# A change to a kernel

A Trainium2 kernel in raw Bass. Each change is traced through the code before it is run; then its result is given, and at the end why.

## The inputs

From the reference program:

~~~python
D_MODEL = 1024
BATCH = 1
SEQ = 512
DEPTH = 2
DEC_BATCH = 8
DEC_SEQ = 1
PAST_LEN = 1024
PAGE_SIZE = 128
F32 = jnp.float32
HEAD_DIM = 64
POOL_WINDOWS = (2, 4, 8, 16)
POOL_GROUPS = len(POOL_WINDOWS)
POOL_DIM = D_MODEL // 4
POOL_GROUP = POOL_DIM // POOL_GROUPS
POOL_BUF = max(POOL_WINDOWS) - 1
NSA_DIM = D_MODEL - POOL_DIM
NSA_HEADS = NSA_DIM // HEAD_DIM
NSA_KV_HEADS = 4
NSA_REP = NSA_HEADS // NSA_KV_HEADS
KV_DIM = NSA_KV_HEADS * HEAD_DIM
CMP_LEN = 32
CMP_STRIDE = 16
SLC_LEN = 64
SLC_TOP = 16
WINDOW = 512
QBLOCK = 128
IN_DIM_EVEN = POOL_DIM + NSA_DIM + 6 * KV_DIM + 3 * NSA_HEADS
RWKV_HEAD = 64
RWKV_HEADS = D_MODEL // RWKV_HEAD
DECAY_LORA = 64
AAA_LORA = 64
MV_LORA = 32
GATE_LORA = 128
LN_X_EPS = 64e-5
D_FF = 4 * D_MODEL
PLE_DIM = 256
RMS_EPS = 1e-6
N_EVEN = (DEPTH + 1) // 2
N_ODD = DEPTH // 2
NEG_INF = -1e30
SEL_BIG = 1e9
kernel_name = 'pool_nsa_rwkv7_hybrid_step'
~~~

The reference program's inputs, by name, type and shape:

~~~text
x_prompt: float32 [1, 512, 1024]
x_sample: float32 [8, 1, 1024]
cache_k: float32 [1, 80, 128, 2, 4, 64]
cache_v: float32 [1, 80, 128, 2, 4, 64]
page_table: int32 [8, 8]
state_win_k: float32 [1, 8, 512, 4, 64]
state_win_v: float32 [1, 8, 512, 4, 64]
state_pool: float32 [1, 8, 15, 256]
state_shift: float32 [1, 8, 1024]
state_wkv: float32 [1, 8, 16, 64, 64]
p_prompt: float32 [2, 1, 512, 256]
p_sample: float32 [2, 8, 1, 256]
norm_mix: float32 [2, 1024]
norm_mlp: float32 [2, 1024]
norm_ple: float32 [2, 1024]
mlp_w1: float32 [2, 1024, 4096]
mlp_w2: float32 [2, 4096, 1024]
ple_proj: float32 [2, 256, 1024]
ple_gate: float32 [2, 1024, 1024]
even_w_in: float32 [1, 1024, 2596]
even_w_out: float32 [1, 1024, 1024]
pool_w: float32 [1, 4, 64, 64]
pool_scale: float32 [1, 256]
q_gain: float32 [1, 64]
k_gain: float32 [1, 3, 64]
cmp_pe: float32 [1, 2, 32, 64]
cmp_w: float32 [1, 2, 32, 64, 64]
rwkv_mu: float32 [1, 6, 1024]
rwkv_wr: float32 [1, 1024, 1024]
rwkv_wk: float32 [1, 1024, 1024]
rwkv_wv: float32 [1, 1024, 1024]
rwkv_wo: float32 [1, 1024, 1024]
rwkv_w0: float32 [1, 1024]
rwkv_w1: float32 [1, 1024, 64]
rwkv_w2: float32 [1, 64, 1024]
rwkv_a0: float32 [1, 1024]
rwkv_a1: float32 [1, 1024, 64]
rwkv_a2: float32 [1, 64, 1024]
rwkv_v0: float32 [0, 1024]
rwkv_v1: float32 [0, 1024, 32]
rwkv_v2: float32 [0, 32, 1024]
rwkv_g1: float32 [1, 1024, 128]
rwkv_g2: float32 [1, 128, 1024]
rwkv_kk: float32 [1, 1024]
rwkv_ka: float32 [1, 1024]
rwkv_rk: float32 [1, 16, 64]
rwkv_lnw: float32 [1, 1024]
rwkv_lnb: float32 [1, 1024]
~~~

## The kernel

This version passes the check below. Parts that the changes do not touch are left out, as marked.

~~~python
import math
from contextlib import ExitStack
import numpy as np
# ... lines 4 to 9 stand in the diff
AX = mybir.AxisListType
D, SEQ, NS, PAST, PAGE = 1024, 512, 8, 1024, 128
T = SEQ + NS
HT = T // 2
KC = D // 128
# ... lines 15 to 17 left out
WIN = 512
# ... lines 19 to 21 left out
UW = 2048
RING = 4
FF = 4 * D
# ... lines 25 to 29 left out
V_MIX, V_MLP, V_PLE, V_MU = 0, 16, 32, 48
V_W0, V_A0, V_KK, V_KA, V_RK, V_LNW, V_LNB = (96 + 8 * i for i in range(7))
V_PS, V_QG, V_KG = 152, 154, 155
NV = 158
# ... lines 34 to 36 left out
TAIL = 16 + 16 + 4 + 1
U_R = U_T0 + TAIL
U_WO = U_R + 12
# ... lines 40 to 97 left out
def build(nc, a, o):
    with ExitStack() as top:
        sb = lambda ctx, name, shape, dt=F32: ctx.enter_context(nc.sbuf_tensor(name, shape, dt))
        sem = lambda name: top.enter_context(nc.semaphore(name))
        P = top.enter_context(nc.psum_tensor("P", [128, 8, 512], F32))
        h = sb(top, "h", [128, KC, T])
        vec = sb(top, "vec", [128, NV])
        ring = sb(top, "ring", [128, RING, UW])
# ... lines 106 to 108 left out
        rstd = sb(top, "rstd", [128, T])
        fixed_in = sem("fixed_in")
# ... lines 111 to 116 stand in the diff
        ssum_ready = sem("ssum_ready")
        rvar_ready = sem("rvar_ready")
        rstd_ready = sem("rstd_ready")
# ... lines 120 to 126 stand in the diff
                self.eng, self.sem, self.key = eng, s, key
                state.setdefault(key, 0)
# ... lines 129 to 132 left out
        halves = lambda ap: ap.rearrange("p (a b) -> p a b", a=2)
        def stream_weights(sp, upto):
# ... lines 135 to 141 stand in the diff
            first = state["tile"]
            n = first
            for g in range(0, len(units), per_group):
                n += 2 * times
                for u in units[g:g + per_group]:
# ... lines 147 to 181 stand in the diff
                for hf in range(2):
# ... lines 183 to 189 stand in the diff
            dve.wait_ge(rstd_ready, i + 1)
# ... lines 191 to 207 stand in the diff
                n2 = n1 + 1
# ... lines 209 to 261 stand in the diff
                Z = sb(c0, "Z", [128, 20, T])
                gates = sb(c0, "gates", [128, NQ + 1, 3 * HEADS])
                Vt = sb(c0, "Vt", [128, 2, NQ, 256])
# ... lines 265 to 267 left out
                KB = lambda b, gp: 8 + 2 * b + gp
                project_in(xn, Z, gates)
                pool_and_values(xn, Z, Vt, Vn)
                with ExitStack() as c1:
                    VCt = sb(c1, "VCt", [64, NS, 256])
                    compress_and_score(xn, Z, KCb, VCt, VCp, KB)
                    sample_attention(xn, gates, Vn, VCt)
# ... lines 275 to 297 stand in the diff
                zsq_ready = sem("zsq_ready")
                zss_ready = sem("zss_ready")
# ... lines 300 to 302 left out
                units = list(range(U_IN, U_IN + 10))
                first = plan(units)
                i = state["norm"]
                state["norm"] += 1
# ... lines 307 to 313 stand in the diff
                        stream_weights(sp, U_IN + 10 + RING)
# ... lines 315 to 322 stand in the diff
                            n = 128 if t < NQ else NS
                            for k in range(KC):
                                mm = pe.matmul(P[0:n, 0, t * 36:t * 36 + 36], xn[:, k, t * 128:t * 128 + n],
                                               wgl[:, k, :], start=k == 0, stop=k == KC - 1)
                        mm.then_inc(logits_ready, 1)
                        for j in range(len(normed)):
# ... lines 329 to 331 left out
                            for hf in range(2):
                                mm = pe.matmul(P[:, 4 + 2 * (j % 2) + hf, 0:HT], headones[:, :],
                                               zsq[:, j % 2, hf * HT:(hf + 1) * HT], start=True, stop=True)
                            mm.then_inc(zss_ready, 1)
# ... lines 336 to 342 stand in the diff
                        act.wait_ge(logits_ready, 1)
                        act.activation(gates[:, 0:NQ, :], P[:, 0, 0:NQ * 36].rearrange("p (t c) -> p t c", t=NQ),
                                       ACT.Sigmoid)
                        step(act.activation(gates[0:NS, NQ, :], P[0:NS, 0, NQ * 36:NQ * 36 + 36], ACT.Sigmoid))
                        act.wait_ge(tile_free, last)
# ... lines 348 to 353 left out
                                act.activation(zsq[:, j % 2, :], Z[:, normed[j], :], ACT.Square)\
                                   .then_inc(zsq_ready, 1)
# ... lines 356 to 362 stand in the diff
                                                   P[:, 4 + 2 * (j % 2):6 + 2 * (j % 2), 0:HT],
                                                   1.0 / HD, EPS, ALU.mult, ALU.add))
                            dve.reciprocal(zr[:, j % 2, :], zr[:, j % 2, :]).then_inc(zvar_ready, 1)
                            dve.wait_ge(zroot_ready, j + 1)
                            col = V_QG if j < 6 else V_KG + 1 + (j - 6) // 2
                            step(dve.scalar_tensor_tensor(out=Z[:, c, :], in0=Z[:, c, :], scalar=vec[:, col:col + 1],
                                                          in1=zr[:, j % 2, :], op0=ALU.mult, op1=ALU.mult))
        def pool_and_values(mix, Z, Vt, Vn):
            with ExitStack() as ctx:
# ... lines 372 to 386 left out
                landed = state["stage"]
                state["stores"] += 48
                W = (2, 4, 8, 16)
                with nc.Block(no_gpsimd_drain=True) as block:
                    @block.sync
                    def _(sp):
                        sp.dma_start(inv[:, :, :], a["invcnt"]).then_inc(stage_in, 16)
                        sp.dma_start(past[:, :, :, :], a["state_pool"]).then_inc(stage_in, 16)
                        sp.dma_start(pw[:, :, :], a["pool_w"]).then_inc(stage_in, 16)
                        sp.dma_start(o["kv"], Z[:, 8:20, :]).then_inc(stores, 16)
                        sp.dma_start(o["pool_p"], Z[:, 0:2, SEQ - 15:SEQ]).then_inc(stores, 16)
                        sp.wait_ge(rows_ready, 1)
                        sp.dma_start(o["pool_s"], newpast[:, :, :, :]).then_inc(stores, 16)
                        sp.wait_ge(stores, state["stores"])
                    @block.tensor
                    def _(pe):
# ... lines 403 to 414 left out
                        pe.wait_ge(stage_in, landed)
# ... lines 416 to 422 left out
                    def _(act):
                        for b in range(2):
                            for gp in range(2):
                                act.wait_ge(turned, 2 * b + gp + 1)
                                act.activation(Vt[:, b, :, gp * 128:(gp + 1) * 128],
                                               P[:, 2 * b + gp, :].rearrange("p (t d) -> p t d", t=NQ),
                                               ACT.Copy).then_inc(vcopied, 1)
                        act.wait_ge(turned, 5)
                        act.activation(Vn[:, :, :], P[0:NS, 4, :].rearrange("p (b d) -> p b d", b=2),
                                       ACT.Copy).then_inc(vcopied, 1)
                    @block.vector
                    def _(dve):
# ... lines 435 to 441 left out
                        src = ext
                        for gi, w in enumerate(W):
                            dst = (wa, wb)[gi % 2]
# ... lines 445 to 449 left out
                            src = dst
# ... lines 451 to 463 left out
        def compress_and_score(mix, Z, KCb, VCt, VCp, KB):
            with ExitStack() as ctx:
# ... lines 466 to 492 left out
                landed = state["stage"]
# ... lines 494 to 499 left out
                with nc.Block(no_gpsimd_drain=True) as block:
# ... lines 501 to 526 left out
                    def _(pe):
# ... lines 528 to 534 left out
                        for s in range(NS + 1):
# ... lines 536 to 544 left out
                            for kv, buf in ((0, kcmp), (1, vcmp)):
# ... lines 546 to 548 left out
                                for l in range(CL):
                                    rows = slice(l, l + CS * (nc_ - 1) + 1, CS)
                                    src = buf[:, s % 2, :, rows] if s < NS else Z[:, KB(kv, 0):KB(kv, 0) + 2, rows]
# ... lines 552 to 629 left out
        def sample_attention(mix, gates, Vn, VCt):
            with ExitStack() as ctx:
                S = sb(ctx, "S", [128, NCOL])
# ... lines 633 to 780 left out
        def prompt_attention(mix, Z, gates, Vt, VCp, KCb, KB):
            with ExitStack() as ctx:
# ... lines 783 to 788 left out
                S = sb(ctx, "S_", [128, 3, 2, 512])
# ... lines 790 to 807 left out
                landed = state["stage"]
# ... lines 809 to 812 left out
                with nc.Block(no_gpsimd_drain=True) as block:
                    @block.sync
                    def _(sp):
                        sp.dma_start(cbias[:, :, :, :], a["cmpbias"]).then_inc(stage_in, 16)
                        sp.dma_start(cok[:, :, :, :], a["cmpok"]).then_inc(stage_in, 16)
                        sp.dma_start(dist[:, :], a["dist"]).then_inc(stage_in, 16)
                    @block.tensor
                    def _(pe):
# ... lines 821 to 860 left out
                        def values(u):
# ... lines 862 to 870 left out
                            first = True
                            for b in range(2):
                                for t in range(i + 1):
                                    pe.matmul(out, Vt[:, b, t, d], PT[:, u % 2, b, t * 128:t * 128 + 128],
                                              start=first, stop=False)
                                    first = False
# ... lines 877 to 886 left out
                    def _(act):
# ... lines 888 to 892 left out
                        for u in range(NUN + 2):
# ... lines 894 to 901 left out
                            if u >= 2:
# ... lines 903 to 907 left out
                                act.activation(PT[:, v % 2, :, 0:n], P[:, 4:6, 0:n], ACT.Copy).then_inc(t_copied, 1)
                    @block.vector
                    def _(dve):
                        step = Chain(dve, dve_step, "dve")
                        dve.wait_ge(stage_in, landed)
# ... lines 913 to 921 left out
                        dve.tensor_tensor(rows, rows, wide(mx), ALU.subtract).then_inc(cmx_ready, 1)
# ... lines 923 to 934 left out
                        def copy_out(pair):
                            dve.wait_ge(o_done, 8 * (pair + 1))
                            dve.tensor_copy(mix[:, 2 + pair, 0:SEQ], P[:, 6 + pair % 2, :]).then_inc(o_copied, 1)
                        for u in range(NUN + 1):
# ... lines 939 to 953 left out
                            if u >= 1:
# ... lines 955 to 958 left out
                                sums = st[:, v % 3, 2:4]
# ... lines 960 to 967 left out
                            if u >= 10 and (u - 10) % 8 == 0:
                                copy_out((u - 10) // 8)
# ... lines 970 to 1002 stand in the diff
                state["stage"] += 64
                landed = state["stage"]
                state["stores"] += 16
# ... lines 1006 to 1018 stand in the diff
                        for j in range(3):
                            w, _, n, _ = ORDER[j][1]
# ... lines 1021 to 1041 stand in the diff
                                   .then_inc(tile_free, 1)
                    @block.vector
                    def _(dve):
                        step = Chain(dve, dve_step, "dve")
                        norm_dve(dve, step, i, xn, V_MIX + KC)
                        dve.wait_ge(xn_ready, (i + 1) * KC)
                        dve.wait_ge(stage_in, landed)
# ... lines 1049 to 1066 stand in the diff
                a2 = sb(ctx, "a2", [64, D])
                sq = sb(ctx, "sq2", [128, 2, T])
                lo_done = sem("lo_done")
# ... lines 1070 to 1075 left out
                landed = state["stage"]
                with nc.Block(no_gpsimd_drain=True) as block:
                    @block.sync
                    def _(sp):
                        sp.dma_start(w2[:, :], a["rwkv_w2"]).then_inc(stage_in, 16)
                        sp.dma_start(a2[:, :], a["rwkv_a2"]).then_inc(stage_in, 16)
                    @block.tensor
                    def _(pe):
                        pe.wait_ge(stage_in, landed)
# ... lines 1085 to 1102 left out
                    def _(act):
                        for n in range(2 * KC):
                            dst, col = ((L, V_W0), (A, V_A0))[n // KC]
                            m = n % KC
                            act.wait_ge(lo_done, n + 1)
                            act.activation(halves(dst[:, m, :]), P[:, 2 * (n % 2):2 * (n % 2) + 2, 0:HT], ACT.Sigmoid,
                                           bias=vec[:, col + m:col + m + 1]).then_inc(lo_free, 1)
                        for m in range(KC):
                            act.wait_ge(kk_ss, m + 1)
                            act.activation(halves(sq[:, m % 2, :]), P[:, 4 + 2 * (m % 2):6 + 2 * (m % 2), 0:HT],
                                           ACT.Sqrt).then_inc(kk_root, 1)
                    @block.vector
                    def _(dve):
                        step = Chain(dve, dve_step, "dve")
                        def square(m):
                            c = V_KK + m
                            step(dve.tensor_scalar(N_[:, m, :], K[:, m, :], vec[:, c:c + 1], None, ALU.mult))
                            dve.tensor_tensor(sq[:, m % 2, :], N_[:, m, :], N_[:, m, :], ALU.mult).then_inc(kk_sq, 1)
# ... lines 1121 to 1140 left out
        def chunks(R, K, V, L, A, N_):
            with ExitStack() as ctx:
# ... lines 1143 to 1163 left out
                S = sb(ctx, "S1", [128, KC, CH])
# ... lines 1165 to 1170 left out
                landed = state["stage"]
# ... lines 1172 to 1176 left out
                    def _(sp):
                        for dst, src in ((tri[:, :], "tri"), (level[:, :, :], "level"), (ident2[:, :], "ident2"),
                                         (restart[:, :, :], "restart")):
                            sp.dma_start(dst, a[src]).then_inc(stage_in, 16)
                        sp.wait_ge(x_ready, NCH + 1)
                        sp.dma_start(o["wkv_p"], X[:, :, :]).then_inc(stores, 16)
                        sp.wait_ge(stores, state["stores"])
# ... lines 1184 to 1419 left out
        def sample_state(R, K, V, L, A, N_):
            with ExitStack() as ctx:
                ident2 = sb(ctx, "ident3", [128, 64])
                S = sb(ctx, "Ss", [128, NS, KC, HD])
# ... lines 1424 to 1432 left out
                landed = state["stage"]
# ... lines 1434 to 1437 left out
                    def _(sp):
                        sp.dma_start(ident2[:, :], a["ident2"]).then_inc(stage_in, 16)
                        sp.dma_start(S[:, :, :, :], a["state_wkv"]).then_inc(stage_in, 16)
                        stream_weights(sp, U_WO + RING)
                        sp.wait_ge(out_ready, 1)
                        sp.dma_start(o["wkv_s"], S[:, :, :, :]).then_inc(stores, 16)
                        sp.wait_ge(stores, state["stores"])
                    @block.tensor
                    def _(pe):
                        for v in range(VECS):
                            for s in range(NS):
                                n = NS * v + s
                                pe.wait_ge(dg_ready, n + 1)
                                if v:
                                    pe.wait_ge(spread_read, n - NS + 1)
                                pe.matmul(P[:, s, :], headones[:, :], dg[:, s, :, :].rearrange("p n j -> p (n j)"),
                                          start=True, stop=True).then_inc(spread, 1)
                    @block.scalar
                    def _(act):
                        act.activation(L[:, :, SEQ:T], L[:, :, SEQ:T], ACT.Exp).then_inc(dec_ready, 1)
# ... lines 1458 to 1496 left out
        def output(R, K, V, O, B, tg):
            with ExitStack() as ctx:
# ... lines 1499 to 1503 left out
                n_read = sem("n_read")
# ... lines 1505 to 1507 left out
                landed = state["stage"]
                with nc.Block(no_gpsimd_drain=True) as block:
                    @block.sync
                    def _(sp):
                        sp.dma_start(g2[:, :], a["rwkv_g2"]).then_inc(stage_in, 16)
                    @block.tensor
                    def _(pe):
                        pe.wait_ge(stage_in, landed)
                        for m in range(KC):
                            if m:
                                pe.wait_ge(n_read, m)
# ... lines 1519 to 1529 left out
                    def _(act):
                        for m in range(KC):
                            act.wait_ge(n_var, m + 1)
                            act.activation(rs[:, :], rs[:, :], ACT.Sqrt).then_inc(n_root, 1)
                    @block.vector
                    def _(dve):
                        step = Chain(dve, dve_step, "dve")
                        sums = lambda j: P[:, 2 * j:2 * j + 2, 0:HT]
                        col = lambda c, m: vec[:, c + m:c + m + 1]
                        for m in range(KC):
                            x = O[:, m, :]
                            step(dve.tensor_tensor(q[:, 1, :], R[:, m, :], K[:, m, :], ALU.mult))
                            dve.tensor_scalar(q[:, 1, :], q[:, 1, :], col(V_RK, m), None, ALU.mult).then_inc(n_ready, 1)
# ... lines 1543 to 1550 left out
                            dve.wait_ge(n_root, m + 1)
                            step(dve.scalar_tensor_tensor(out=x, in0=x, scalar=col(V_LNW, m), in1=rs[:, :],
# ... lines 1553 to 1561 stand in the diff
                sp.dma_start(h[:, :, :], a["x"]).then_inc(fixed_in, 16)
                sp.dma_start(vec[:, :], a["vec"]).then_inc(fixed_in, 16)
                sp.dma_start(ones[:, :], a["ones"]).then_inc(fixed_in, 16)
                sp.dma_start(ident[:, :], a["ident"]).then_inc(fixed_in, 16)
                sp.dma_start(headones[:, :], a["headones"]).then_inc(fixed_in, 16)
                stream_weights(sp, RING)
                sp.wait_ge(fixed_in, 80)
# ... lines 1569 to 1572 left out
        with nc.Block(no_gpsimd_drain=True) as block:
            @block.sync
            def _(sp):
                sp.dma_start(o["y"], h[:, :, :]).then_inc(stores, 16)
                state["stores"] += 16
                sp.wait_ge(stores, state["stores"])
def kernel(**inputs):
# ... lines 1580 to 1582 left out
    fm = lambda v: np.ascontiguousarray(v.reshape(v.shape[0], -1, 128).transpose(2, 1, 0))
    cols = lambda v: v.reshape(-1, 128).T
# ... lines 1585 to 1591 stand in the diff
    w_in = x["even_w_in"][0]
    wq = w_in[:, 256:1024].reshape(D, HEADS, HD)[:, order].reshape(D, 768)
    w_big = np.concatenate([w_in[:, :256], wq, w_in[:, 1024:2560]], 1)
    w_out = x["even_w_out"][0]
    w_out = np.concatenate([w_out[:256], w_out[256:].reshape(HEADS, HD, D)[order].reshape(768, D)], 0)
    units = [unit_in(w_big), unit_in(w_out)]
# ... lines 1598 to 1604 stand in the diff
    vec = np.concatenate(
        [cols(x["norm_mix"]), cols(x["norm_mlp"]), cols(x["norm_ple"]), cols(x["rwkv_mu"])]
# ... lines 1607 to 1617 left out
    ws = x["state_win_v"][0].reshape(NS, WIN // 128, 128, 256).transpose(0, 2, 1, 3)
# ... lines 1619 to 1671 left out
~~~

## The check

Each version is built for the chip and then run in the instruction-level simulator with its race detector on. The run must end, and the outputs must be finite and agree with the reference within bounds. A version can fail by a data race, a semaphore race, a deadlock, NaN or inf, wrong values, a read of memory that it has not written, or a refusal by the build. The simulator fills memory that was never written with NaN and refuses most reads of bytes that still belong to an earlier tile. The race detector takes semaphore waits and drains, with what follows from them, as order. Queue order serves between TensorE's matmuls and transposes, except in the row-tile case below; on another engine it does not order a compute instruction's write after an earlier compute instruction's read, whatever the distance. It also counts as data races, when nothing orders them, two engines on one PSUM bank and 32-partition quadrant, reads included; two matmuls from different row tiles of one tiling mode into one bank and quadrant; and two Pool instructions in which different Q7 cores both read or both write the same 16 partitions, the cores being counted from each operand's start partition. A wait on an engine's compute instruction covers its earlier compute instructions. Most reads of SBUF or PSUM bytes last written under another tensor's name are refused, padding included.

## Change 1, to the kernel above

~~~diff
--- before.py
+++ after.py
@@ -4,6 +4,7 @@
 import concourse.bass as bass
 from concourse import mybir
 F32 = mybir.dt.float32
+F32R = mybir.dt.float32r
 I32 = mybir.dt.int32
 ALU = mybir.AluOpType
 ACT = mybir.ActivationFunctionType
@@ -111,6 +112,10 @@
         stage_in = sem("stage_in")
         weight_in = [sem(f"weight_in{i}") for i in range(RING)]
         stores = sem("stores")
+        whead_ready = sem("whead_ready")
+        wsplit_ready = sem("wsplit_ready")
+        xhead_ready = sem("xhead_ready")
+        xsplit_ready = sem("xsplit_ready")
         tile_done = sem("tile_done")
         tile_free = sem("tile_free")
         sq_ready = sem("sq_ready")
@@ -120,7 +125,7 @@
         xn_ready = sem("xn_ready")
         dve_step = sem("dve_step")
         act_step = sem("act_step")
-        state = {"unit": 0, "tile": 0, "norm": 0, "stage": 0, "stores": 0}
+        state = {"split": 0, "unit": 0, "tile": 0, "norm": 0, "stage": 0, "stores": 0}
         last_tile_of = {}
         class Chain:
             def __init__(self, eng, s, key):
@@ -135,7 +140,7 @@
             upto = min(upto, NU)
             for u in range(state["unit"], upto):
                 if u >= RING:
-                    sp.wait_ge(tile_done, last_tile_of[u - RING])
+                    sp.wait_ge(wsplit_ready, u - RING + 1)
                 sp.dma_start(ring[:, u % RING, :], a["weights"][u]).then_inc(weight_in[u % RING], 16)
             state["unit"] = max(upto, state["unit"])
         def plan(units, per_group=1, times=1):
@@ -147,35 +152,60 @@
                     last_tile_of[u] = n
             state["tile"] = n
             return first
-        def dense(pe, first, units, rhs, nk=KC, cols=256, per_group=1, times=1, chunk_ready=None):
+        def dense(pe, first, units, ws, x, nk=KC, cols=256, per_group=1, times=1, chunk_ready=None):
+            xh, xl = x
             n = first
             for g in range(0, len(units), per_group):
                 for rep in range(times):
-                    if n - first >= 4 or n >= 4:
+                    if n >= 4:
                         pe.wait_ge(tile_free, n - 2)
                     for i, u in enumerate(units[g:g + per_group]):
-                        pe.wait_ge(weight_in[u % RING], 16 * (u // RING + 1))
+                        pe.wait_ge(wsplit_ready, u + 1)
                         for m in range(2):
                             for k in range(nk):
-                                if chunk_ready and m == 0:
+                                if chunk_ready and m == 0 and rep == 0:
                                     chunk_ready(i * nk + k)
-                                w = ring[:, u % RING, k * cols + (2 * rep + m) * 128:k * cols + (2 * rep + m + 1) * 128]
-                                for hf in range(2):
-                                    mm = pe.matmul(P[:, n // 2 % 2 * 4 + 2 * m + hf, 0:HT], w,
-                                                   rhs(i * nk + k)[:, hf * HT:(hf + 1) * HT],
-                                                   start=i == 0 and k == 0,
-                                                   stop=i == per_group - 1 and k == nk - 1)
+                                c = slice(k * cols + (2 * rep + m) * 128, k * cols + (2 * rep + m + 1) * 128)
+                                wh, wl = ws[:, u % 2, 0, c], ws[:, u % 2, 1, c]
+                                first_k, last_k = i == 0 and k == 0, i == per_group - 1 and k == nk - 1
+                                for w, xs in ((wh, xh), (wh, xl), (wl, xh)):
+                                    for hf in range(2):
+                                        mm = pe.matmul(P[:, n // 2 % 2 * 4 + 2 * m + hf, 0:HT], w,
+                                                       xs[:, i * nk + k, hf * HT:(hf + 1) * HT],
+                                                       start=first_k and w is wh and xs is xh,
+                                                       stop=last_k and w is wl)
                             if i == per_group - 1:
                                 mm.then_inc(tile_done, 1)
                     n += 2
+        def split_weights(pool, units, ws):
+            for j, u in enumerate(units):
+                pool.wait_ge(weight_in[u % RING], 16 * (u // RING + 1))
+                if j >= 2:
+                    pool.wait_ge(tile_done, last_tile_of[u - 2])
+                pool.tensor_copy(ws[:, u % 2, 0, :], ring[:, u % RING, :]).then_inc(whead_ready, 1)
+                pool.wait_ge(whead_ready, u + 1)
+                pool.tensor_tensor(ws[:, u % 2, 1, :], ring[:, u % RING, :], ws[:, u % 2, 0, :].bitcast(F32),
+                                   ALU.subtract).then_inc(wsplit_ready, 1)
+        def take_splits(n):
+            state["split"] += n
+            return state["split"] - n
+        def split_head(act, src, dst):
+            act.activation(dst, src, ACT.Copy).then_inc(xhead_ready, 1)
+        def split_rest(dve, n, src, xh, dst):
+            dve.wait_ge(xhead_ready, n + 1)
+            dve.tensor_tensor(dst, src, xh.bitcast(F32), ALU.subtract).then_inc(xsplit_ready, 1)
         def tile(n):
             b = n // 2 % 2 * 4 + n % 2 * 2
             return P[:, b:b + 2, 0:HT]
-        def norm_act(act, i, dst):
+        def norm_act(act, i, dst, halves_of=None):
             for k in range(KC):
                 act.activation(dst[:, k, :], h[:, k, :], ACT.Square).then_inc(sq_ready, 1)
             act.wait_ge(rvar_ready, i + 1)
             act.activation(rstd[:, :], rstd[:, :], ACT.Sqrt).then_inc(rstd_ready, 1)
+            if halves_of:
+                for k in range(KC):
+                    act.wait_ge(xn_ready, i * KC + k + 1)
+                    split_head(act, dst[:, k, :], halves_of[0][:, k, :])
         def norm_pe(pe, i, dst):
             for k in range(KC):
                 pe.wait_ge(sq_ready, i * KC + k + 1)
@@ -183,7 +213,7 @@
                     mm = pe.matmul(P[:, 6 + hf, 0:HT], ones[:, :], dst[:, k, hf * HT:(hf + 1) * HT],
                                    start=k == 0, stop=k == KC - 1)
             mm.then_inc(ssum_ready, 1)
-        def norm_dve(dve, step, i, dst, col):
+        def norm_dve(dve, step, i, dst, col, halves_of=None, n=0):
             dve.wait_ge(ssum_ready, i + 1)
             step(dve.tensor_scalar(halves(rstd[:, :]), P[:, 6:8, 0:HT], 1.0 / D, EPS, ALU.mult, ALU.add))
             dve.reciprocal(rstd[:, :], rstd[:, :]).then_inc(rvar_ready, 1)
@@ -191,17 +221,29 @@
             for k in range(KC):
                 dve.scalar_tensor_tensor(out=dst[:, k, :], in0=h[:, k, :], scalar=vec[:, col + k:col + k + 1],
                                          in1=rstd[:, :], op0=ALU.mult, op1=ALU.mult).then_inc(xn_ready, 1)
+                if halves_of and k >= 2:
+                    split_rest(dve, n + k - 2, dst[:, k - 2, :], halves_of[0][:, k - 2, :], halves_of[1][:, k - 2, :])
+            for k in range(KC - 2, KC):
+                if halves_of:
+                    split_rest(dve, n + k, dst[:, k, :], halves_of[0][:, k, :], halves_of[1][:, k, :])
         def tail(layer, u0):
+            HC = FF // 128 // 2
             with ExitStack() as ctx:
-                u = sb(ctx, f"u{layer}", [128, KC, T])
-                hid = sb(ctx, f"hid{layer}", [128, FF // 128, T])
-                pl = sb(ctx, f"pl{layer}", [128, 2, T])
-                hid_ready = sem(f"hid_ready{layer}")
+                ws = sb(ctx, f"ws_t{layer}", [128, 2, 2, UW], F32R)
+                u = [sb(ctx, f"u{n}{layer}", [128, KC, T], F32R) for n in "hl"]
+                hid = [sb(ctx, f"hid{n}{layer}", [128, HC, T], F32R) for n in "hl"]
+                full = sb(ctx, f"full{layer}", [128, KC, T])
+                act_ = sb(ctx, f"act{layer}", [128, 2, T])
+                sqr = sb(ctx, f"sqr{layer}", [128, 2, T])
+                pl, pls = full[:, 0:2, :], [x[:, 0:2, :] for x in hid]
+                sq_done = sem(f"hid_squared{layer}")
                 block = ctx.enter_context(nc.Block(no_gpsimd_drain=True))
-                up, down = list(range(u0, u0 + 16)), list(range(u0 + 16, u0 + 32))
+                halves_ = []
+                for b in range(2):
+                    up = list(range(u0 + 16 * b, u0 + 16 * b + 8))
+                    down = list(range(u0 + 16 * b + 8, u0 + 16 * b + 16))
+                    halves_.append((up, plan(up), down, plan(down, per_group=2)))
                 gate, proj = list(range(u0 + 32, u0 + 36)), [u0 + 36]
-                t_up = plan(up)
-                t_down = plan(down, per_group=4)
                 t_gate = plan(gate)
                 t_proj = plan(proj, times=4)
                 n1 = state["norm"]
@@ -209,53 +251,85 @@
                 state["norm"] += 2
                 state["stage"] += 16
                 landed = state["stage"]
+                x_1 = take_splits(KC)
+                x_hid = [take_splits(HC) for _ in range(2)]
+                x_pl = take_splits(2)
+                x_2 = take_splits(KC)
+                ready = lambda pe, n: (lambda k: pe.wait_ge(xsplit_ready, n + k + 1))
                 @block.sync
                 def _(sp):
-                    sp.dma_start(pl[:, :, :], a["p"][layer]).then_inc(stage_in, 16)
+                    stream_weights(sp, u0 + 16)
+                    sp.wait_ge(xsplit_ready, x_1 + KC)
+                    sp.dma_start(pl, a["p"][layer]).then_inc(stage_in, 16)
                     stream_weights(sp, u0 + TAIL + RING)
+                @block.gpsimd
+                def _(pool):
+                    split_weights(pool, range(u0, u0 + TAIL), ws)
                 @block.tensor
                 def _(pe):
-                    norm_pe(pe, n1, u)
-                    dense(pe, t_up, up, lambda k: u[:, k, :],
-                          chunk_ready=lambda k: pe.wait_ge(xn_ready, n1 * KC + k + 1))
-                    dense(pe, t_down, down, lambda k: hid[:, k, :], per_group=4,
-                          chunk_ready=lambda k: pe.wait_ge(hid_ready, k + 1))
+                    norm_pe(pe, n1, full)
+                    for b, (up, t_up, down, t_down) in enumerate(halves_):
+                        dense(pe, t_up, up, ws, u, chunk_ready=ready(pe, x_1))
+                        dense(pe, t_down, down, ws, hid, per_group=2, chunk_ready=ready(pe, x_hid[b]))
                     pe.wait_ge(tile_free, t_gate)
-                    norm_pe(pe, n2, u)
-                    dense(pe, t_gate, gate, lambda k: u[:, k, :],
-                          chunk_ready=lambda k: pe.wait_ge(xn_ready, n2 * KC + k + 1))
-                    pe.wait_ge(stage_in, landed)
-                    dense(pe, t_proj, proj, lambda k: pl[:, k, :], nk=2, cols=D, times=4)
+                    norm_pe(pe, n2, full)
+                    dense(pe, t_gate, gate, ws, u, chunk_ready=ready(pe, x_2))
+                    dense(pe, t_proj, proj, ws, pls, nk=2, cols=D, times=4, chunk_ready=ready(pe, x_pl))
                 @block.scalar
                 def _(act):
-                    norm_act(act, n1, u)
-                    for m in range(FF // 128):
-                        act.wait_ge(tile_done, t_up + m + 1)
-                        act.activation(halves(hid[:, m, :]), tile(t_up + m), ACT.Relu).then_inc(tile_free, 1)
+                    norm_act(act, n1, full, u)
+                    for b, (up, t_up, down, t_down) in enumerate(halves_):
+                        for m in range(HC + 1):
+                            if m < HC:
+                                if m >= 2 or b:
+                                    act.wait_ge(sq_done, HC * b + m - 1)
+                                act.wait_ge(tile_done, t_up + m + 1)
+                                act.activation(halves(act_[:, m % 2, :]), tile(t_up + m), ACT.Relu)\
+                                   .then_inc(tile_free, 1)
+                            if m:
+                                act.wait_ge(sq_done, HC * b + m)
+                                split_head(act, sqr[:, (m - 1) % 2, :], hid[0][:, m - 1, :])
+                        if b == 0:
+                            act.wait_ge(tile_done, t_down + KC)
+                    act.wait_ge(stage_in, landed)
                     act.wait_ge(tile_free, t_gate)
-                    norm_act(act, n2, u)
+                    for k in range(2):
+                        split_head(act, pl[:, k, :], pls[0][:, k, :])
+                    act.wait_ge(xsplit_ready, x_pl + 2)
+                    norm_act(act, n2, full, u)
+                    act.wait_ge(xsplit_ready, x_2 + KC)
                     for m in range(KC):
                         act.wait_ge(tile_done, t_gate + m + 1)
-                        act.activation(halves(hid[:, m, :]), tile(t_gate + m), ACT.Sigmoid).then_inc(tile_free, 1)
+                        act.activation(halves(full[:, m, :]), tile(t_gate + m), ACT.Sigmoid).then_inc(tile_free, 1)
                 @block.vector
                 def _(dve):
                     step = Chain(dve, dve_step, "dve")
-                    norm_dve(dve, step, n1, u, V_MLP + KC * layer)
-                    for m in range(FF // 128):
-                        dve.wait_ge(tile_free, t_up + m + 1)
-                        dve.tensor_tensor(hid[:, m, :], hid[:, m, :], hid[:, m, :], ALU.mult).then_inc(hid_ready, 1)
-                    for m in range(KC):
-                        dve.wait_ge(tile_done, t_down + m + 1)
-                        hv = halves(h[:, m, :])
-                        dve.tensor_tensor(hv, hv, tile(t_down + m), ALU.add).then_inc(tile_free, 1)
-                    norm_dve(dve, step, n2, u, V_PLE + KC * layer)
+                    norm_dve(dve, step, n1, full, V_MLP + KC * layer, u, x_1)
+                    for b, (up, t_up, down, t_down) in enumerate(halves_):
+                        for m in range(HC + 2):
+                            if m < HC:
+                                dve.wait_ge(tile_free, t_up + m + 1)
+                                if m >= 2:
+                                    dve.wait_ge(xsplit_ready, x_hid[b] + m - 1)
+                                dve.tensor_tensor(sqr[:, m % 2, :], act_[:, m % 2, :], act_[:, m % 2, :], ALU.mult)\
+                                   .then_inc(sq_done, 1)
+                            if m >= 1 and m <= HC:
+                                split_rest(dve, x_hid[b] + m - 1, sqr[:, (m - 1) % 2, :], hid[0][:, m - 1, :],
+                                           hid[1][:, m - 1, :])
+                        for m in range(KC):
+                            dve.wait_ge(tile_done, t_down + m + 1)
+                            hv = halves(h[:, m, :])
+                            dve.tensor_tensor(hv, hv, tile(t_down + m), ALU.add).then_inc(tile_free, 1)
+                    for k in range(2):
+                        split_rest(dve, x_pl + k, pl[:, k, :], pls[0][:, k, :], pls[1][:, k, :])
+                    norm_dve(dve, step, n2, full, V_PLE + KC * layer, u, x_2)
                     dve.wait_ge(tile_free, t_proj)
                     for m in range(KC):
                         dve.wait_ge(tile_done, t_proj + m + 1)
-                        gv = halves(hid[:, m, :])
+                        gv = halves(full[:, m, :])
                         dve.tensor_tensor(gv, gv, tile(t_proj + m), ALU.mult).then_inc(tile_free, 1)
                         dve.wait_ge(tile_free, t_proj + m + 1)
-                        step(dve.tensor_tensor(h[:, m, :], h[:, m, :], hid[:, m, :], ALU.add))
+                        step(dve.tensor_tensor(h[:, m, :], h[:, m, :], full[:, m, :], ALU.add))
         def layer0():
             with ExitStack() as c0:
                 xn = sb(c0, "xn0", [128, KC, T])
@@ -275,23 +349,38 @@
                 prompt_attention(xn, Z, gates, Vt, VCp, KCb, KB)
                 add_product(xn, list(range(U_OUT, U_OUT + 4)), "w_out")
         def add_product(x, units, name):
-            first = plan(units)
-            with nc.Block(no_gpsimd_drain=True) as block:
-                @block.sync
-                def _(sp):
-                    stream_weights(sp, units[-1] + 1 + RING)
-                @block.tensor
-                def _(pe):
-                    dense(pe, first, units, lambda k: x[:, k, :])
-                @block.vector
-                def _(dve):
-                    for m in range(KC):
-                        dve.wait_ge(tile_done, first + m + 1)
-                        hv = halves(h[:, m, :])
-                        dve.tensor_tensor(hv, hv, tile(first + m), ALU.add).then_inc(tile_free, 1)
+            with ExitStack() as ctx:
+                ws = sb(ctx, "ws_" + name, [128, 2, 2, UW], F32R)
+                xs = [sb(ctx, f"x{n}_{name}", [128, KC, T], F32R) for n in "hl"]
+                first = plan(units)
+                x0 = take_splits(KC)
+                with nc.Block(no_gpsimd_drain=True) as block:
+                    @block.sync
+                    def _(sp):
+                        stream_weights(sp, units[-1] + 1 + RING)
+                    @block.gpsimd
+                    def _(pool):
+                        split_weights(pool, units, ws)
+                    @block.tensor
+                    def _(pe):
+                        dense(pe, first, units, ws, xs, chunk_ready=lambda k: pe.wait_ge(xsplit_ready, x0 + k + 1))
+                    @block.scalar
+                    def _(act):
+                        for k in range(KC):
+                            split_head(act, x[:, k, :], xs[0][:, k, :])
+                    @block.vector
+                    def _(dve):
+                        for k in range(KC):
+                            split_rest(dve, x0 + k, x[:, k, :], xs[0][:, k, :], xs[1][:, k, :])
+                        for m in range(KC):
+                            dve.wait_ge(tile_done, first + m + 1)
+                            hv = halves(h[:, m, :])
+                            dve.tensor_tensor(hv, hv, tile(first + m), ALU.add).then_inc(tile_free, 1)
         def project_in(xn, Z, gates):
             with ExitStack() as ctx:
                 wgl = sb(ctx, "wgl", [128, KC, 3 * HEADS])
+                ws = sb(ctx, "ws_in", [128, 2, 2, UW], F32R)
+                xs = [sb(ctx, f"x{n}_in", [128, KC, T], F32R) for n in "hl"]
                 zsq = sb(ctx, "zsq", [128, 2, T])
                 zr = sb(ctx, "zr", [128, 2, T])
                 logits_ready = sem("logits_ready")
@@ -307,7 +396,11 @@
                 state["stage"] += 16
                 landed = state["stage"]
                 last = first + 20
+                x0 = take_splits(KC)
                 with nc.Block(no_gpsimd_drain=True) as block:
+                    @block.gpsimd
+                    def _(pool):
+                        split_weights(pool, units, ws)
                     @block.sync
                     def _(sp):
                         sp.dma_start(wgl[:, :, :], a["wgl"]).then_inc(stage_in, 16)
@@ -315,8 +408,7 @@
                     @block.tensor
                     def _(pe):
                         norm_pe(pe, i, xn)
-                        dense(pe, first, units, lambda k: xn[:, k, :],
-                              chunk_ready=lambda k: pe.wait_ge(xn_ready, i * KC + k + 1))
+                        dense(pe, first, units, ws, xs, chunk_ready=lambda k: pe.wait_ge(xsplit_ready, x0 + k + 1))
                         pe.wait_ge(stage_in, landed)
                         pe.wait_ge(tile_free, last)
                         for t in range(NQ + 1):
@@ -336,7 +428,7 @@
                     @block.scalar
                     def _(act):
                         step = Chain(act, act_step, "act")
-                        norm_act(act, i, xn)
+                        norm_act(act, i, xn, xs)
                         for m in range(20):
                             act.wait_ge(tile_done, first + m + 1)
                             act.activation(halves(Z[:, m, :]), tile(first + m), ACT.Copy).then_inc(tile_free, 1)
@@ -356,7 +448,7 @@
                     @block.vector
                     def _(dve):
                         step = Chain(dve, dve_step, "dve")
-                        norm_dve(dve, step, i, xn, V_MIX)
+                        norm_dve(dve, step, i, xn, V_MIX, xs, x0)
                         for j, c in enumerate(normed):
                             dve.wait_ge(zss_ready, j + 1)
                             step(dve.tensor_scalar(halves(zr[:, j % 2, :]),
@@ -970,33 +1062,39 @@
                         copy_out(NUN // 8 - 1)
         def layer1():
             with ExitStack() as c0:
-                R, K, V = (sb(c0, n, [128, KC, T]) for n in ("R", "K", "V"))
-                tg = sb(c0, "tg", [128, T])
-                tw = sb(c0, "tw", [64, T])
-                ta = sb(c0, "ta", [64, T])
-                mix_and_project(R, K, V, tw, ta, tg)
-                L = sb(c0, "L", [128, KC, T])
-                A = sb(c0, "A", [128, KC, T])
-                N_ = sb(c0, "N_", [128, KC, T])
-                rates(R, K, L, A, N_, tw, ta)
-                chunks(R, K, V, L, A, N_)
-                sample_state(R, K, V, L, A, N_)
-                output(R, K, V, L, A, tg)
+                R = sb(c0, "R", [128, KC, T])
+                with ExitStack() as c1:
+                    K, V = (sb(c1, n, [128, KC, T]) for n in ("K", "V"))
+                    tg = sb(c1, "tg", [128, T])
+                    tw = sb(c1, "tw", [64, T])
+                    ta = sb(c1, "ta", [64, T])
+                    mix_and_project(R, K, V, tw, ta, tg)
+                    L = sb(c1, "L", [128, KC, T])
+                    A = sb(c1, "A", [128, KC, T])
+                    N_ = sb(c1, "N_", [128, KC, T])
+                    rates(R, K, L, A, N_, tw, ta)
+                    chunks(R, K, V, L, A, N_)
+                    sample_state(R, K, V, L, A, N_)
+                    output(R, K, V, L, A, tg)
+                add_product(R, list(range(U_WO, U_WO + 4)), "wo")
         def mix_and_project(R, K, V, tw, ta, tg):
             with ExitStack() as ctx:
                 xn = sb(ctx, "xn1", [128, KC, T])
                 xx = sb(ctx, "xx", [128, KC, T])
-                xm = sb(ctx, "xm", [128, KC, T])
-                prev = sb(ctx, "prev", [128, KC, NS])
-                lw = sb(ctx, "lw", [128, KC, 64])
-                la = sb(ctx, "la", [128, KC, 64])
-                lg = sb(ctx, "lg", [128, KC, 128])
+                xf = V[:, 5:7, :]
+                xm = [sb(ctx, "xm" + n, [128, KC, T], F32R) for n in "hl"]
+                ws = sb(ctx, "ws_mix", [128, 2, 2, UW], F32R)
+                lw = [V[:, 0, k * 64:k * 64 + 64] for k in range(KC)]
+                la = [V[:, 1, k * 64:k * 64 + 64] for k in range(KC)]
+                lg = [V[:, 2 + k // 4, k % 4 * 128:k % 4 * 128 + 128] for k in range(KC)]
+                prev = V[:, 4, 0:KC * NS].rearrange("p (k s) -> p k s", k=KC)
                 mixed = sem("mixed")
-                low_done = sem("low_done")
                 low_free = sem("low_free")
+                low_used = sem("low_used")
                 normed = sem("normed")
                 ORDER = ((1, (lw, tw, 64, ACT.Tanh)), (4, (la, ta, 64, ACT.Copy)), (5, (lg, tg, 128, ACT.Sigmoid)),
                          (0, R), (2, K), (3, V))
+                x0 = take_splits(3 * KC)
                 firsts = [plan(list(range(U_R + 4 * j, U_R + 4 * j + 4))) for j in range(3)]
                 i = state["norm"]
                 state["norm"] += 1
@@ -1006,13 +1104,19 @@
                 with nc.Block(no_gpsimd_drain=True) as block:
                     @block.sync
                     def _(sp):
-                        for dst, src in ((prev, "state_shift"), (lw, "rwkv_w1"), (la, "rwkv_a1"), (lg, "rwkv_g1")):
-                            sp.dma_start(dst[:, :, :], a[src]).then_inc(stage_in, 16)
+                        for dst, src in ((prev, a["state_shift"]),
+                                         (V[:, 0, 0:512], a["rwkv_w1"].rearrange("p k c -> p (k c)")),
+                                         (V[:, 1, 0:512], a["rwkv_a1"].rearrange("p k c -> p (k c)")),
+                                         (V[:, 2:4, 0:512], a["rwkv_g1"].rearrange("p (b k) c -> p b (k c)", b=2))):
+                            sp.dma_start(dst, src).then_inc(stage_in, 16)
                         stream_weights(sp, U_WO)
                         sp.wait_ge(normed, 1)
                         sp.dma_start(o["shift"], xn[:, :, SEQ - 1:T]).then_inc(stores, 16)
                         stream_weights(sp, U_WO + 1)
                         sp.wait_ge(stores, state["stores"])
+                    @block.gpsimd
+                    def _(pool):
+                        split_weights(pool, range(U_R, U_WO), ws)
                     @block.tensor
                     def _(pe):
                         norm_pe(pe, i, xn)
@@ -1021,21 +1125,27 @@
                             for k in range(KC):
                                 pe.wait_ge(mixed, j * KC + k + 1)
                                 for hf in range(2):
-                                    mm = pe.matmul(P[0:n, 2 * j + hf, 0:HT], w[:, k, :],
-                                                   xm[:, k, hf * HT:(hf + 1) * HT], start=k == 0, stop=k == KC - 1)
-                            mm.then_inc(low_done, 1)
+                                    mm = pe.matmul(P[0:n, 2 * j + hf, 0:HT], w[k],
+                                                   xf[:, k % 2, hf * HT:(hf + 1) * HT], start=k == 0,
+                                                   stop=k == KC - 1)
+                                mm.then_inc(low_used, 1)
                         pe.wait_ge(low_free, 3)
                         for j in range(3):
-                            dense(pe, firsts[j], list(range(U_R + 4 * j, U_R + 4 * j + 4)), lambda k: xm[:, k, :],
-                                  chunk_ready=lambda k, j=j: pe.wait_ge(mixed, (3 + j) * KC + k + 1))
+                            dense(pe, firsts[j], list(range(U_R + 4 * j, U_R + 4 * j + 4)), ws, xm,
+                                  chunk_ready=lambda k, j=j: pe.wait_ge(xsplit_ready, x0 + j * KC + k + 1))
                     @block.scalar
                     def _(act):
                         norm_act(act, i, xn)
                         for j in range(3):
                             _, dst, n, f = ORDER[j][1]
-                            act.wait_ge(low_done, j + 1)
+                            act.wait_ge(low_used, KC * (j + 1))
                             act.activation(halves(dst[0:n, :]), P[0:n, 2 * j:2 * j + 2, 0:HT], f).then_inc(low_free, 1)
                         for j, dst in enumerate((R, K, V)):
+                            for k in range(KC):
+                                act.wait_ge(mixed, (3 + j) * KC + k + 1)
+                                if k == 0 and j:
+                                    act.wait_ge(tile_done, firsts[j])
+                                split_head(act, xf[:, k % 2, :], xm[0][:, k, :])
                             for m in range(KC):
                                 act.wait_ge(tile_done, firsts[j] + m + 1)
                                 act.activation(halves(dst[:, m, :]), tile(firsts[j] + m), ACT.Copy)\
@@ -1049,18 +1159,21 @@
                         dve.tensor_tensor(xx[:, :, 1:SEQ], xn[:, :, 0:SEQ - 1], xn[:, :, 1:SEQ], ALU.subtract)\
                            .then_inc(normed, 1)
                         dve.tensor_scalar(xx[:, :, 0:1], xn[:, :, 0:1], -1.0, None, ALU.mult)
-                        step(dve.tensor_tensor(xx[:, :, SEQ:T], prev[:, :, :], xn[:, :, SEQ:T], ALU.subtract))
+                        step(dve.tensor_tensor(xx[:, :, SEQ:T], prev, xn[:, :, SEQ:T], ALU.subtract))
                         dve.wait_ge(normed, 1)
                         for j, (mu, _) in enumerate(ORDER):
-                            if 1 <= j <= 3:
-                                dve.wait_ge(low_done, j)
-                            elif j > 3:
-                                dve.wait_ge(tile_done, firsts[j - 4] + KC)
                             for k in range(KC):
+                                n = j * KC + k
+                                if 2 <= n < 3 * KC + 2:
+                                    dve.wait_ge(low_used, n - 1)
                                 c = V_MU + KC * mu + k
-                                dve.scalar_tensor_tensor(out=xm[:, k, :], in0=xx[:, k, :], scalar=vec[:, c:c + 1],
+                                dve.scalar_tensor_tensor(out=xf[:, k % 2, :], in0=xx[:, k, :], scalar=vec[:, c:c + 1],
                                                          in1=xn[:, k, :], op0=ALU.mult, op1=ALU.add)\
                                    .then_inc(mixed, 1)
+                                if j >= 3:
+                                    if k == 0 and j > 3:
+                                        dve.wait_ge(tile_done, firsts[j - 3])
+                                    split_rest(dve, x0 + n - 3 * KC, xf[:, k % 2, :], xm[0][:, k, :], xm[1][:, k, :])
         def rates(R, K, L, A, N_, tw, ta):
             with ExitStack() as ctx:
                 w2 = sb(ctx, "w2", [64, D])
@@ -1553,9 +1666,8 @@
                                                           op0=ALU.mult, op1=ALU.mult))
                             step(dve.scalar_tensor_tensor(out=x, in0=x, scalar=col(V_LNB, m), in1=q[:, 1, :],
                                                           op0=ALU.add, op1=ALU.add))
-                            dve.tensor_tensor(halves(x), halves(x), sums(2), ALU.mult).then_inc(n_read, 1)
+                            dve.tensor_tensor(halves(R[:, m, :]), halves(x), sums(2), ALU.mult).then_inc(n_read, 1)
                             dve.wait_ge(n_read, m + 1)
-                add_product(O, list(range(U_WO, U_WO + 4)), "wo")
         with nc.Block(no_gpsimd_drain=True) as block:
             @block.sync
             def _(sp):
@@ -1585,7 +1697,7 @@
     def unit_in(w):
         return w.reshape(KC, 128, -1, 256).transpose(2, 1, 0, 3).reshape(-1, 128, UW)
     def unit_down(w):
-        return w.reshape(4, KC, 128, 4, 256).transpose(3, 0, 2, 1, 4).reshape(-1, 128, UW)
+        return w.reshape(2, 2, KC, 128, 4, 256).transpose(0, 4, 1, 3, 2, 5).reshape(2, 8, 128, UW)
     def unit_ple(w):
         return w.reshape(2, 128, D).transpose(1, 0, 2).reshape(1, 128, UW)
     order = [(2 * gp + g2) * REP + r for gp in range(2) for r in range(REP) for g2 in range(2)]
@@ -1598,7 +1710,8 @@
     for l in range(2):
         if l == 1:
             units += [unit_in(x[n][0]) for n in ("rwkv_wr", "rwkv_wk", "rwkv_wv", "rwkv_wo")]
-        units += [unit_in(x["mlp_w1"][l]), unit_down(x["mlp_w2"][l]), unit_in(x["ple_gate"][l]),
+        up, down = unit_in(x["mlp_w1"][l]).reshape(2, 8, 128, UW), unit_down(x["mlp_w2"][l])
+        units += [up[0], down[0], up[1], down[1], unit_in(x["ple_gate"][l]),
                   unit_ple(x["ple_proj"][l])]
     kg = x["k_gain"][0]
     two = lambda v: np.concatenate([v, v])[:, None]
~~~

### Trace

1. Hunks in order.
   - F32R is added, with four semaphores: whead_ready, wsplit_ready, xhead_ready, xsplit_ready. The state gains "split".
   - stream_weights waits on wsplit_ready instead of tile_done.
   - dense issues three F32R products per k into the same banks, `n // 2 % 2 * 4 + 2 * m + hf`.
   - split_weights (Pool), split_head (ACT) and split_rest (DVE) are new. norm_act and norm_dve gain splits.
   - tail gets ws, u, hid, full, act_, sqr and sq_done. The MLP runs in two halves, up, down, up, down.
   - add_product and project_in get ws and xs.
   - layer1 scopes R outside K and V. mix_and_project puts lw, la, lg, prev and xf inside V and uses low_used.
   - output writes R. unit_down and the unit order change on the host.

2. Host order. w2 is viewed as (b, i, k, p, g, c) and transposed to (b, g, i, p, k, c), giving 8 units per half as 4 groups of 2. dense with per_group=2 indexes `i * nk + k` from 0 to 15, and HC = 16. up[b] has 8 units, hence 16 tiles. The orders agree.

3. Weight splits. For unit u the Pool waits weight_in, copies the head, waits `whead_ready, u + 1`, then subtracts. Does the head copy of u overwrite slot u % 2 while it is being read? It follows `pool.wait_ge(tile_done, last_tile_of[u - 2])`. PE reached that count only after `wsplit_ready` u-1, so both PE's reads and the Pool's own read are covered. Down unit i=0 of group g needs group g-1 finished, and that group's two units are already split, so no cycle arises. The ring refill waits `wsplit_ready, u - RING + 1`. In the tail of layer 0 the last refill, u0+TAIL+3, needs u0+TAIL splits, all made by the end of that block. Both Pool operands start at partition 0. PE waits for each block's last split, so the missing Pool drain leaves nothing open.

4. Matmul flags. The first of (wh,xh), (wh,xl), (wl,xh) starts at i=0, k=0. The last stops at the final i and k. Each (m, hf) pair has its own bank, so no start clears another open group. Both operands are F32R, produced by writes with F32R outputs, and 260 columns fit a bank. The Trainium skill states nothing against these operands.

5. Space in the tail, per partition. ws 32768, u 33280, hid 66560, full 16640, act_ 4160 and sqr 4160 make 157568. At the top h 16640, vec 632, ring 32768 and rstd 2080 make 52120. The declarations of ones, ident and headones are left out; at 512 each they add 1536, for 211224 in all. The Trainium skill's SBUF page gives 224 − 16 = 208 KiB, which is 212992. It fits by about 1,600 bytes.
   In mix: R, K, V 49920; tg, tw, ta 6240; xn, xx 33280; xm 33280; ws 32768. With the top that is 209144, which fits.

6. mix_and_project. xf slot k%2 at n=2 waits low_used 1, and at n=25 waits 24, the final count. At n=26, does stt overwrite xf before split_rest 24 has read it? split_rest 25 waited for ACT's head 25, which waited `mixed` 26. That increment's instruction follows split_rest 24 on DVE, so the wait covers it. ACT writes V only after tile_done of the third product, which needs every xsplit. xm is rewritten after `tile_done, firsts[j]` on ACT and `firsts[j - 3]` on DVE (j=4 gives firsts[1], the end of R). This closes.

7. Output and add_product. R[:, m] was last read by a `step`-chained multiply earlier in the same trip, so writing R is ordered. R outlives c1, and add_product reads it under its own name after a block end.

8. Tail buffers. act_[m%2] at m=2 waits sq_done 1. At b=1, m=0 it waits 15, which is square 14 from the same slot. sqr at m=2 waits xsplit x_hid+1, which is split_rest 0. hid is rewritten in half 1 after `act.wait_ge(tile_done, t_down + KC)`, when PE has read it. pl lands in full after xsplit x_1+8, when both splitters have read it. ACT squares into full only after xsplit x_pl+2. These close.

9. Counter tile_free in the tail, which both ACT (up, gate) and DVE (down, proj) increment. Are the handovers ordered?
   - up to down: DVE has waited `tile_free, t_up + m + 1` for every m, so its increments follow ACT's.
   - down to gate: `act.wait_ge(tile_free, t_gate)` orders it.
   - gate to proj: `dve.wait_ge(tile_free, t_proj)` orders it.
   - down of half 0 to up of half 1 is new. ACT waits only `tile_done, t_down + KC`, a PE count, which says nothing about DVE's last additions.

10. Numbers for that handover, with T = t_up of half 1. Down tiles 6 and 7 are numbers T-2 and T-1, and their releases by DVE bring tile_free to T.
    - PE at n=T waits `tile_free, n - 2` = T-2, so releases of down 6 and 7 may be outstanding. Its x waits concern x_1 splits, long met.
    - PE finishes T and T+1. ACT at m=0 waits sq_done 15 and at m=1 waits 16, both squares from half 0. It runs two Relus and increments tile_free twice.
    - Its first wait on anything DVE does after the down additions is `sq_done` 17, after both of those increments.
    - PE at n=T+2 waits tile_free >= T. The value T-2 plus ACT's two increments meets it, and so does T-2 plus DVE's two.

    Does another path order DVE's last two increments before ACT's? The Pool depends on tile_done only, and SP on wsplit_ready and an old xsplit value. No path exists. The wait can be met by different increments.

11. Consequence. Pair T+2 has the same bank half as T-2, since they differ by 4. PE could write the banks DVE is still reading in `dve.tensor_tensor(hv, hv, tile(t_down + m), ALU.add)`, a PSUM hazard as well. In time DVE's two short additions probably finish during PE's 96 matmuls per pair, so values would likely be right. The ordering is still missing, and the check demands it.

12. Weighing. Steps 2 to 8 close. The fault is the tile_free handover in tail layer 0: increments by DVE and ACT are unordered while PE waits on their sum. It exists on every schedule as a missing order. The ambiguous wait comes before the bank reuse it guards, so a semaphore race is forecast ahead of a data race. The thin space margin ranks next.

Verdict before the run: it fails with a semaphore race (chance of passing: 12 in 100).

### Result

The version failed with a semaphore race.

~~~text
SemaphoreRace: PE (I-9474) waits for semaphore $112 tile_free >= 52, which can be met by DVE (I-11970) (incremented it to 51), DVE (I-11972) (incremented it to 52) and also by DVE (I-11970) (incremented it to 51), Activation (I-11722) (incremented it to 53): on hardware the wait may pass after either.
~~~

## Trying a fix

Steps 9 and 10 found this: T is 52, so PE's `tile_free` >= 52 precedes pair 54. DVE's additions supply 51 and 52, and ACT's half-1 Relu, shown as 53, is unordered against them. ACT must wait for half 0's last release; the other handovers already have such waits.

~~~diff
--- before.py
+++ after.py
@@ -291,5 +291,5 @@
                                 split_head(act, sqr[:, (m - 1) % 2, :], hid[0][:, m - 1, :])
                         if b == 0:
-                            act.wait_ge(tile_done, t_down + KC)
+                            act.wait_ge(tile_free, t_down + KC)
                     act.wait_ge(stage_in, landed)
                     act.wait_ge(tile_free, t_gate)
~~~

`t_down + KC` is half 1's `t_up`, so ACT's next increments follow every DVE release PE counts. DVE reaches them after `tile_done`, so hid reuse stays guarded. The additions need no later ACT work, so no cycle arises. No tensor, count or space changes. The main risk is a second fault in layer 1, which the first run did not reach; its waits in `mix_and_project` appear to close. Chance of passing: 84 in 100.

The patched version passed the check.

The pass confirms that one handover wait cures the fault; the single hunk was tested alone, so nothing else carried it. The forecast's second fault in layer 1 did not appear. No run on a chip was made. Given up is an overlap: ACT's first Relu of half 1 may no longer precede DVE's last addition of half 0. No other printed handover needs mending.

## Why change 1 failed

The check fails a version by a semaphore race. An increment that a wait does not count must be ordered after that wait or after the increments that the wait counts; ACT's first release of half 1 was ordered after neither. Before the change each tail ran one up and one down product, and DVE waited for every up release before its additions, so no handover back from down to up existed.

By the code, an early pass lets PE start pair 54 in banks 4 to 7, where DVE may still read tile 51. The Trainium skill's PSUM page makes an overlap of such a write and read a collision, in which the read mostly gets wrong data. DVE must lag by at least PE's whole pair of 96 matmuls, and for tile 51, which lies in banks 6 and 7, by the 48 of tile 54 as well; this was not run.

The trace in hindsight. Steps 9 and 10 decided it, and they hold. Step 10 pairs T-2 with two ACT increments; one from DVE and one from ACT also meet the wait, and both fit the code. The bank hazard of step 11 has the same missing order, and the patched version does not have it. The result and the patched version settle that space, the F32R operands and the reuse of V raise no objection in the check. The total in step 5 rested on a guess of 512 bytes each for ones, ident and headones, whose lines are left out.

To carry over. When two engines raise one counter, check for each wait on it that every increment that the wait does not count is ordered after that wait or after the increments that it counts. A wait on the producer's count, as here, need not give that order.
